# A change to a kernel

A Trainium2 kernel in raw Bass for eight cores. Each change is traced through the code before it is run; then its result is given, and at the end why.

## The inputs

From the reference program:

~~~python
D_MODEL = 1024
BATCH = 8
SEQ = 2048
DEPTH = 2
DEC_BATCH = 128
DEC_SEQ = 8
PAST_LEN = 16384
N_META = 16
D_CONV = D_MODEL
CONV_W = 31
D_POOL = D_MODEL
POOL_WINDOWS = (2, 4, 8, 16)
N_POOL_GROUPS = len(POOL_WINDOWS)
POOL_GC = D_POOL // N_POOL_GROUPS
POOL_MAX = max(POOL_WINDOWS)
D_FF = ((8 * D_MODEL // 3 + 127) // 128) * 128
FFN_CONV_W = 3
D_IN = 2 * D_CONV + D_POOL + 2 * D_MODEL
EPS = 1e-6
def setup_inputs(seed: int = 0) -> dict:
    key = jax.random.key(seed)
    ks = jax.random.split(key, 24)
    f32 = jnp.float32
    nrm = lambda k, shape, s: (jax.random.normal(k, shape, f32) * s)
    return {
        "x_prompt": nrm(ks[0], (BATCH, SEQ, D_MODEL), 1.0),
        "x_sample": nrm(ks[1], (DEC_BATCH, DEC_SEQ, D_MODEL), 1.0),
        "state_conv": nrm(ks[2], (DEPTH, DEC_BATCH, CONV_W - 1, D_CONV), 0.5),
        "state_pool": nrm(ks[3], (DEPTH, DEC_BATCH, POOL_MAX - 1, D_POOL), 1.0),
        "state_ffn": nrm(ks[4], (DEPTH, DEC_BATCH, FFN_CONV_W - 1, 2 * D_FF), 1.0),
        "meta_tokens": nrm(ks[5], (N_META, D_MODEL), 1.0),
        "norm1_g": 1.0 + nrm(ks[6], (DEPTH, D_MODEL), 0.02),
        "w_in": nrm(ks[7], (DEPTH, D_MODEL, D_IN), D_MODEL ** -0.5),
        "conv_dw": nrm(ks[8], (DEPTH, CONV_W, D_CONV), CONV_W ** -0.5),
        "conv_b": nrm(ks[9], (DEPTH, D_CONV), 0.02),
        "ln_g": 1.0 + nrm(ks[10], (DEPTH, D_CONV), 0.02),
        "ln_b": nrm(ks[11], (DEPTH, D_CONV), 0.02),
        "w_conv_out": nrm(ks[12], (DEPTH, D_CONV, D_MODEL), D_CONV ** -0.5),
        "w_pool": nrm(ks[13], (DEPTH, N_POOL_GROUPS, POOL_GC, POOL_GC), POOL_GC ** -0.5),
        "pool_scale": 1.0 + nrm(ks[14], (DEPTH, D_POOL), 0.02),
        "w_out": nrm(ks[15], (DEPTH, D_MODEL, D_MODEL), D_MODEL ** -0.5),
        "norm2_g": 1.0 + nrm(ks[16], (DEPTH, D_MODEL), 0.02),
        "w_up": nrm(ks[17], (DEPTH, D_MODEL, 2 * D_FF), D_MODEL ** -0.5),
        "ffn_dw": nrm(ks[18], (DEPTH, FFN_CONV_W, 2 * D_FF), FFN_CONV_W ** -0.5),
        "w_down": nrm(ks[19], (DEPTH, D_FF, D_MODEL), D_FF ** -0.5),
        "final_g": 1.0 + nrm(ks[20], (D_MODEL,), 0.02),
    }
~~~

## The kernel

This version passes the check below. Parts that the changes do not touch are left out, as marked.

~~~python
import numpy as np
from contextlib import ExitStack
import concourse.bass as bass
import concourse.mybir as mybir
from concourse.bass_utils import run_bass_kernel_spmd
F32 = mybir.dt.float32
BF16 = mybir.dt.bfloat16
AF = mybir.ActivationFunctionType
ALU = mybir.AluOpType
D = 1024
NCH = 8
SEQ = 2048
NMETA = 16
NSEQ = 16
DSEQ = 8
NS = NSEQ * DSEQ
NTOK = NMETA + SEQ + NS
DEPTH = 2
DFF = 2816
NF = 22
# ... lines 21 to 26 stand in the diff
MAXT = 1168
V_N1G, V_CB, V_LNG, V_LNB, V_PS, V_N2G, V_FG = 0, 2, 4, 6, 8, 10, 12
NVEC = 13
class Seg:
    def __init__(self, kind, lo, n, pc):
        self.kind, self.lo, self.n, self.pc = kind, lo, n, pc
class Tile:
    def __init__(self, idx, lo, n, segs):
        self.idx, self.lo, self.n, self.segs = idx, lo, n, segs
class Group:
    def __init__(self, idx, p0, pw, has_s):
        self.idx, self.p0, self.pw, self.has_s = idx, p0, pw, has_s
        self.first, self.last = idx == 0, has_s
        self.tg = pw + (NS if has_s else 0)
        self.tiles = [Tile(i, 512 * i, 512, [Seg("P", 512 * i, 512, 0)]) for i in range(pw // 512)]
        lo = 512 * (pw // 512)
        segs = [Seg("P", lo, pw - lo, 0)] if lo < pw else []
# ... lines 44 to 48 left out
        self.end = self.nt - 1
GROUPS = [Group(0, 0, 1024, False), Group(1, 1024, 1040, True)]
class Sig:
    def __init__(self, handle, name, old, step=1):
        self.sem, self.name, self.step = handle, name, step
        self.at = old.at if old else {}
        self.known, self.count = bool(old), 0
    def hit(self, key):
        self.count += self.step
        self.at[key] = self.count
        return self.sem
class Engine:
    def __init__(self, eng):
        self.e, self.seen = eng, {}
    def wait_ge(self, sig, key):
        v = sig.at[key] if sig.known else sig.at.get(key, 0)
# ... lines 65 to 73 stand in the diff
        self.es = es = ExitStack()
        self.old = old
        di = lambda name, shape: nc.dram_tensor(name, shape, F32, kind="ExternalInput").ap()
        do = lambda name, shape: nc.dram_tensor(name, shape, F32, kind="ExternalOutput").ap()
        a = self.ap = {}
        a["tokens"] = di("tokens", [128, NCH * NTOK])
# ... lines 80 to 97 left out
        a["ncs_old"] = do("ncs_old", [DEPTH, NSEQ, 22, D])
        a["nps_old"] = do("nps_old", [DEPTH, NSEQ, 7, D])
        a["ncs"] = do("ncs", [DEPTH, 128, NCH * NS])
        a["nps"] = do("nps", [DEPTH, 128, NCH * NS])
        a["nfs"] = do("nfs", [DEPTH, 128, 2 * NF * 2 * NSEQ])
        sb = lambda name, shape, dt=BF16: es.enter_context(nc.sbuf_tensor(name, shape, dt))
        self.bank = [es.enter_context(nc.psum_tensor(f"bank{i}", [128, 512], F32)) for i in range(8)]
        self.wslot = [sb(f"wslot{i}", [128, 8, 256]) for i in range(NSLOT)]
        self.ident = sb("ident", [128, 128], F32)
# ... lines 107 to 115 stand in the diff
        self.fw = [sb(f"fw{l}", [128, 2 * NF, 3], F32) for l in range(DEPTH)]
        self.hista = [sb(f"hista{l}", [128, NCH, 30]) for l in range(DEPTH)]
        self.histz = [sb(f"histz{l}", [128, NCH, 15]) for l in range(DEPTH)]
        self.histf = [sb(f"histf{l}", [128, 2 * NF, 2]) for l in range(DEPTH)]
        self.sffn = sb("sffn", [128, 2 * NF, 2 * NSEQ])
        self.x = sb("x", [128, NCH, MAXT], F32)
        self.h = sb("h", [128, NCH, MAXT])
        self.sq = [sb(f"sq{i}", [128, 512]) for i in range(3)]
        self.f = [sb(f"f{i}", [128, 512], F32) for i in range(4)]
        self.awid = awid = 30 + 1040 + NSEQ * 38
        with ExitStack() as one:
            self.cs = one.enter_context(nc.sbuf_tensor("cs", [128, NCH, MAXT], BF16))
            with ExitStack() as four:
                self.shift = [four.enter_context(nc.sbuf_tensor("shift0", [128, 4, self.awid], BF16))]
            self.pm = one.enter_context(nc.sbuf_tensor("pm", [128, NCH, MAXT], BF16))
            self.sconv = one.enter_context(nc.sbuf_tensor("sconv", [128, NCH, NSEQ * 30], BF16))
            self.spool = one.enter_context(nc.sbuf_tensor("spool", [128, NCH, NSEQ * 15], BF16))
        self.act = sb("act", [128, NF, MAXT])
        zwid, fwid = 15 + 1040 + NSEQ * 23, 2 + 1040 + NSEQ * 10
        with ExitStack() as two:
            sbt = lambda name, shape, dt=BF16: two.enter_context(nc.sbuf_tensor(name, shape, dt))
            self.vext = [sbt(f"vext{i}", [128, fwid]) for i in range(2)]
            self.gext = [sbt(f"gext{i}", [128, fwid]) for i in range(2)]
# ... lines 139 to 145 stand in the diff
            self.shift.append(five.enter_context(nc.sbuf_tensor("shift1", [128, 4, awid], BF16)))
        self.lnA = sb("lnA", [128, MAXT], F32)
        self.lnB = sb("lnB", [128, MAXT], F32)
        self.lz = [sb("lz0", [128, 512], F32)]
        self.lnrest = sb("lnrest", [128, 4 * awid - 4 * MAXT - 1024])
        with ExitStack() as six:
# ... lines 152 to 158 stand in the diff
        self.aext = [b[:, 3:] for b in self.aful]
        self.lsg = [sb(f"lsg{i}", [128, 512], F32) for i in range(3)]
        self.lz += [sb(f"lz{i}", [128, 512], F32) for i in (1, 2)]
        was = old.s if old else {}
        self.s = {n: Sig(es.enter_context(nc.semaphore(f"s_{n}")), n, was.get(n)) for n in SIGS}
        dma = lambda n: Sig(es.enter_context(nc.semaphore(n)), n, was.get(n), 16)
# ... lines 165 to 171 left out
        self.pool, self.sp = Engine(nc.gpsimd), Engine(nc.sync)
        self.plan = weight_plan(a)
        self.wi = {tag: i for i, (tag, _, _) in enumerate(self.plan)}
        self.bk = old.bk if old else {}
def weight_plan(a):
    plan = []
    for G in GROUPS:
        for l in range(DEPTH):
            g = G.idx
            win, wup, wdn = a["w_in"][l], a["w_up"][l], a["w_down"][l]
# ... lines 182 to 191 stand in the diff
            for q in range(4):
                plan.append((("wo", g, l, q), a["w_out"][l, q], 8))
            for q in range(11):
                plan.append((("uv", g, l, q), wup[q], 8))
                plan.append((("ug", g, l, q), wup[11 + q], 8))
# ... lines 197 to 201 left out
def xcols(G, t):
    lo = NCH * (G.p0 + t.lo)
    return slice(lo, lo + NCH * t.n)
def sview(t, G, H):
    w = H + DSEQ
    return t[:, H + G.pw:H + G.pw + NSEQ * w].rearrange("p (s w) -> p s w", w=w)
def ext(t, G, H, seg, back):
    if seg.kind == "P":
        lo = H + seg.lo - back
        return t[:, lo:lo + seg.n]
    return sview(t, G, H)[:, :, H - back:H - back + DSEQ]
def cols(b, seg):
    v = b[:, seg.pc:seg.pc + seg.n]
    return v if seg.kind == "P" else v.rearrange("p (s t) -> p s t", t=DSEQ)
def tails(G, t, H):
    out = []
    for seg in t.segs if G.last else []:
        if seg.kind == "P":
            lo = max(seg.lo, G.pw - H)
            if seg.lo + seg.n > lo:
                out.append((0, seg.pc + lo - seg.lo, seg.lo + seg.n - lo, lo - (G.pw - H)))
        else:
            out.append((1, seg.pc, seg.n, 0))
    return out
# ... lines 226 to 232 left out
def pe_program(K):
    nc, pe, S, bk = K.nc, K.pe, K.s, K.bk
    freed = {}
    ring = [0]
    def take(name):
        b = ring[0] % NRING
        ring[0] += 1
        bk[name] = b
        return b
# ... lines 242 to 251 left out
    def weight(*tag):
        i = K.wi[tag]
        pe.wait_ge(K.wload[i % NSLOT], i)
        return K.wslot[i % NSLOT]
    def dense(b, w, cc, src, t, sig, key, nkc=8):
        for kc in range(nkc):
            ins = nc.tensor.matmul(K.bank[b][:, 0:t.n], lhsT=w[:, kc, 128 * cc:128 * (cc + 1)], rhs=src[:, kc, t.lo:t.lo + t.n],
                                   start=(kc == 0), stop=(kc == nkc - 1))
        ins.then_inc(S[sig].hit(key), 1)
    pe.wait_ge(S["const"], "all")
    for G in GROUPS:
        g = G.idx
        for l in range(DEPTH):
            norm("n1", G, l)
            def conv(c):
                r, w = K.shift[c % 2], K.dcv[c % 2]
                pe.wait_ge(S["dcv"], (g, l, c))
                for t in G.tiles:
                    i = (g, l, c, t.idx)
                    b = take(("cv",) + i)
                    if b in freed:
                        pe.wait_ge(*freed[b])
                    pe.wait_ge(K.rin[c % 2], (g, l, c))
                    for seg in t.segs:
                        for j in range(CJ):
                            for q in range(4):
                                ins = nc.tensor.matmul(cols(K.bank[b][32 * q:32 * q + 32, :], seg), lhsT=w[:, 4 * j + q, :],
                                                       rhs=ext(r[:, q, :], G, 30, seg, 4 * j), start=(j == 0), stop=(j == CJ - 1))
                    ins.then_inc(S["cv"].hit(i), 1)
                    freed[b] = (S["cs"], i)
            for q in range(4):
                wa, wg = weight("za", g, l, q), weight("zg", g, l, q)
# ... lines 284 to 301 left out
            def ln_sums():
                u = hook[0] - 2
                hook[0] += 1
                if sum_unit(G, u):
                    t, c = sum_unit(G, u)
                    i = (g, l, t.idx, c)
                    if c == 0 and t.idx > 0:
                        pe.wait_ge(S["lna"], (g, l, t.idx - 1))
                    elif c == 0 and "ln" in freed:
                        pe.wait_ge(*freed["ln"])
                        pe.wait_ge(*freed["bank6"])
                    elif c == 0:
                        pe.wait_ge(*freed["bank6"])
                    pe.wait_ge(S["cs"], (g, l, c, t.idx))
                    nc.tensor.matmul(K.bank[6][:, 0:t.n], lhsT=K.onesD[:, :], rhs=K.cs[:, c, t.lo:t.lo + t.n],
                                     start=(c == 0), stop=(c == NCH - 1))
                    pe.wait_ge(S["lsq"], i)
                    nc.tensor.matmul(K.bank[7][:, 0:t.n], lhsT=K.onesD[:, :], rhs=K.sq[sq_slot(K, ("ln",) + i)][:, 0:t.n],
# ... lines 320 to 372 stand in the diff
                for cc in range(2):
                    for t in G.tiles:
                        i = (g, l, 2 * q + cc, t.idx)
                        b = take(("wco",) + i)
                        if b in freed:
                            pe.wait_ge(*freed[b])
                        pe.wait_ge(S["cso"], (g, l, t.idx, NCH - 1))
# ... lines 380 to 386 left out
            for q in range(4):
                wo = weight("wo", g, l, q)
# ... lines 389 to 399 left out
            def gate_conv(f, t):
# ... lines 401 to 407 left out
                for seg in t.segs:
                    for k in range(3):
                        ins = nc.tensor.matmul(cols(K.bank[b], seg), lhsT=K.d3[f % 2][:, k, :], rhs=ext(K.gext[f % 2], G, 2, seg, 2 - k),
# ... lines 411 to 413 left out
            for q in range(11):
                wv, wg = weight("uv", g, l, q), weight("ug", g, l, q)
# ... lines 416 to 451 left out
def act_program(K):
    nc, act, S, bk = K.nc, K.act_e, K.s, K.bk
# ... lines 454 to 487 left out
    for G in GROUPS:
        g = G.idx
        for l in range(DEPTH):
            norm("n1", G, l)
            def conv_out(c):
                for t in G.tiles:
                    i = (g, l, c, t.idx)
                    act.wait_ge(S["cv"], i)
                    nc.scalar.activation(out=K.cs[:, c, t.lo:t.lo + t.n], in_=K.bank[bk.get(("cv",) + i, 0)][:, 0:t.n], func=AF.Identity,
                                         bias=K.vecs[:, c, V_CB + l:V_CB + l + 1]).then_inc(S["cs"].hit(i), 1)
# ... lines 498 to 509 left out
            def ln_work():
                u = hook[0]
                hook[0] += 1
                if sum_unit(G, u):
                    t, c = sum_unit(G, u)
                    act.wait_ge(S["cs"], (g, l, c, t.idx))
                    square(("ln", g, l, t.idx, c), K.cs[:, c, t.lo:t.lo + t.n], t.n, "lsq")
                for t in G.tiles:
                    i = (g, l, t.idx)
                    if u == ab_hook(G, t.idx):
                        act.wait_ge(S["ls"], i + (NCH - 1,))
                        if sds:
                            act.wait_ge(S["rs"], sds[-1])
                        if t.idx > 0:
                            act.wait_ge(S["lna"], (g, l, t.idx - 1))
                        nc.scalar.activation(out=K.f[0][:, 0:t.n], in_=K.bank[6][:, 0:t.n], func=AF.Square).then_inc(S["lm2"].hit(i), 1)
                        act.wait_ge(S["lvar"], i)
                        nc.scalar.activation(out=K.f[0][:, 0:t.n], in_=K.f[1][:, 0:t.n], func=AF.Sqrt,
                                             bias=K.epsc[:, 0:1]).then_inc(S["lsd"].hit(i), 1)
                j = u - apply_hook(G, 0)
                if 0 <= j < NCH * G.nt:
                    ln_apply(j)
            def ln_apply(j):
# ... lines 533 to 535 left out
                if j == 0:
                    act.wait_ge(S["cv"], (g, l, NCH - 1, G.end))
# ... lines 538 to 540 left out
                act.wait_ge(S["lu2"], i)
                u_ = K.f[1 + j % 3]
                gc, bc = K.vecs[:, c, V_LNG + l:V_LNG + l + 1], K.vecs[:, c, V_LNB + l:V_LNB + l + 1]
                nc.scalar.activation(out=K.lsg[k % 3][:, 0:t.n], in_=u_[:, 0:t.n], func=AF.Sigmoid, scale=gc, bias=bc)
                nc.scalar.activation(out=K.lz[k % 3][:, 0:t.n], in_=u_[:, 0:t.n], func=AF.Identity, scale=gc,
                                     bias=bc).then_inc(S["lz"].hit(i), 1)
                lsgs.append((S["cso"], i))
# ... lines 548 to 586 stand in the diff
                        bk[("sg", "b") + i] = s
# ... lines 588 to 593 stand in the diff
                for t in G.tiles:
                    i = (g, l, d, t.idx)
                    act.wait_ge(S["ga"], i)
                    s = sg_take()
                    bk[("sg", "c") + i] = s
                    nc.scalar.activation(out=K.sg[s][:, 0:t.n], in_=K.bank[bk.get(("ga",) + i, 0)][:, 0:t.n],
                                         func=AF.Sigmoid).then_inc(S["sgc"].hit(i), 1)
# ... lines 601 to 617 left out
            for f in range(NF):
                for t in G.tiles:
# ... lines 620 to 625 left out
                    for x, side, fc in ((K.vext[f % 2], "uv", f), (K.gext[f % 2], "ug", NF + f)):
# ... lines 627 to 634 left out
                        for seg in t.segs:
                            ins = nc.scalar.activation(out=ext(x, G, 2, seg, 0), in_=cols(b, seg), func=AF.Copy)
                        ins.then_inc(S["vx" if side == "uv" else "gx"].hit(i), 1)
                        if side == "uv":
# ... lines 639 to 642 left out
                            nc.scalar.activation(out=K.acc[k % 4][:, 0:t.n], in_=b[:, 0:t.n], func=AF.Identity,
                                                 scale=K.fw[l][:, f, 2:3]).then_inc(S["av"].hit(i), 1)
# ... lines 645 to 650 left out
def dve_program(K):
    nc, dve, S, bk = K.nc, K.dve, K.s, K.bk
    def norm(kind, G, l, v):
        for t in G.tiles:
            i = (kind, G.idx, l, t.idx)
            dve.wait_ge(S["sd"], i)
            if hns:
                dve.wait_ge(*hns[-1])
            nc.vector.reciprocal(out=K.f[1][:, 0:t.n], in_=K.f[0][:, 0:t.n]).then_inc(S["rs"].hit(i), 1)
            dve.wait_ge(S["rs"], i)
            for c in range(NCH):
                x = K.x[:, c, t.lo:t.lo + t.n]
                sig, key = ("yf", (G.idx, t.idx, c)) if kind == "fin" else ("hn", i + (c,))
                nc.vector.scalar_tensor_tensor(out=x if kind == "fin" else K.h[:, c, t.lo:t.lo + t.n], in0=x, scalar=K.vecs[:, c, v:v + 1],
                                               in1=K.f[1][:, 0:t.n], op0=ALU.mult, op1=ALU.mult).then_inc(S[sig].hit(key), 1)
            hns.append((S[sig], key))
    def fill(G, buf, H, hist, state, sig, key):
        if G.first:
            ins = nc.vector.memset(buf[:, 0:H], 0.0)
        else:
            ins = nc.vector.tensor_copy(out=buf[:, 0:H], in_=hist)
# ... lines 672 to 684 stand in the diff
            if l == 0:
                for t in G.tiles:
                    dve.wait_ge(K.xin[t.idx], g)
            if G.has_s:
                dve.wait_ge(S["stin"], ("p", l))
# ... lines 690 to 693 left out
            for c in range(NCH):
                ae = K.aext[c % 2]
                if c == 0 and (g, l) != (0, 0):
                    pg, pl_ = (g, l - 1) if l else (g - 1, DEPTH - 1)
                    dve.wait_ge(S["cso"], (pg, pl_, GROUPS[pg].end, NCH - 1))
                if c > 1:
                    dve.wait_ge(S["cv"], (g, l, c - 2, G.end))
# ... lines 701 to 710 left out
                for t in G.tiles:
# ... lines 712 to 717 left out
                    for seg in t.segs:
                        ins = nc.vector.tensor_tensor(out=ext(ae, G, 30, seg, 0), in0=cols(ba, seg), in1=cols(s, seg), op=ALU.mult)
# ... lines 720 to 722 left out
                    nc.vector.tensor_copy(out=K.hista[l][:, c, :], in_=ae[:, G.pw:G.pw + 30]).then_inc(S["sha"].hit((g, l, c)), 1)
            hook = [0]
            def ln_work():
                u = hook[0]
                hook[0] += 1
                for t in G.tiles:
                    i = (g, l, t.idx)
                    if u == ab_hook(G, t.idx):
                        A, B = K.lnA[:, t.lo:t.lo + t.n], K.lnB[:, t.lo:t.lo + t.n]
                        dve.wait_ge(S["lm2"], i)
                        dve.wait_ge(S["ls"], i + (NCH - 1,))
                        dve.wait_ge(*hns[-1])
                        if t.idx > 0:
                            dve.wait_ge(S["lsd"], (g, l, t.idx - 1))
                        nc.vector.tensor_tensor(out=K.f[1][:, 0:t.n], in0=K.bank[7][:, 0:t.n], in1=K.f[0][:, 0:t.n],
                                                op=ALU.subtract).then_inc(S["lvar"].hit(i), 1)
                        dve.wait_ge(S["lsd"], i)
                        nc.vector.reciprocal(out=A, in_=K.f[0][:, 0:t.n]).then_inc(S["lu"].hit(("A",) + i), 1)
                        dve.wait_ge(S["lu"], ("A",) + i)
                        nc.vector.scalar_tensor_tensor(out=B, in0=K.bank[6][:, 0:t.n], scalar=-1.0, in1=A, op0=ALU.mult,
                                                       op1=ALU.mult).then_inc(S["lna"].hit(i), 1)
                j = u - apply_hook(G, 0)
                if 0 <= j < NCH * G.nt:
                    t, c = G.tiles[j // NCH], j % NCH
                    i = (g, l, t.idx, c)
                    dve.wait_ge(S["lna"], (g, l, t.idx))
                    if j >= 3:
                        t3, c3 = G.tiles[(j - 3) // NCH], (j - 3) % NCH
                        dve.wait_ge(S["lz"], (g, l, t3.idx, c3))
                    elif j == 0:
                        dve.wait_ge(S["lna"], (g, l, G.end))
                    u_ = K.f[1 + j % 3]
                    nc.vector.tensor_tensor(out=u_[:, 0:t.n], in0=K.cs[:, c, t.lo:t.lo + t.n], in1=K.lnA[:, t.lo:t.lo + t.n],
                                            op=ALU.mult).then_inc(S["lu"].hit(i), 1)
                    dve.wait_ge(S["lu"], i)
                    nc.vector.tensor_tensor(out=u_[:, 0:t.n], in0=u_[:, 0:t.n], in1=K.lnB[:, t.lo:t.lo + t.n],
                                            op=ALU.add).then_inc(S["lu2"].hit(i), 1)
                j -= 2
                if 0 <= j < NCH * G.nt:
                    t, c = G.tiles[j // NCH], j % NCH
                    i = (g, l, t.idx, c)
                    k = bk.get(("ls",) + i, 0)
# ... lines 765 to 808 stand in the diff
                        nc.vector.scalar_tensor_tensor(out=K.pm[:, d, t.lo:t.lo + t.n], in0=K.bank[bk.get(("wp",) + i, 0)][:, 0:t.n],
                                                       scalar=K.vecs[:, d, V_PS + l:V_PS + l + 1],
                                                       in1=K.sg[bk.get(("sg", "b") + i, 0)][:, 0:t.n], op0=ALU.mult,
                                                       op1=ALU.mult).then_inc(S["pm"].hit(i), 1)
            while hook[0] < apply_hook(G, NCH * G.nt) + 2:
                ln_work()
            for d in range(NCH):
                for t in G.tiles:
                    i = (g, l, d, t.idx)
                    dve.wait_ge(S["wco"], i)
                    dve.wait_ge(S["sgc"], i)
                    s, pm = K.sg[bk.get(("sg", "c") + i, 0)][:, 0:t.n], K.pm[:, d, t.lo:t.lo + t.n]
                    nc.vector.tensor_tensor(out=s, in0=K.bank[bk.get(("wco",) + i, 0)][:, 0:t.n], in1=s, op=ALU.mult).then_inc(S["gam"].hit(i), 1)
                    dve.wait_ge(S["gam"], i)
                    dve.wait_ge(S["pm"], i)
                    nc.vector.tensor_tensor(out=pm, in0=s, in1=pm, op=ALU.add).then_inc(S["gat"].hit(i), 1)
# ... lines 825 to 829 left out
                    nc.vector.tensor_tensor(out=x, in0=K.bank[bk.get(("wo",) + i, 0)][:, 0:t.n], in1=x, op=ALU.add).then_inc(S["xo"].hit(i), 1)
# ... lines 831 to 843 left out
            for f in range(NF):
# ... lines 845 to 858 left out
                for t in G.tiles:
# ... lines 860 to 863 left out
                    for k, sig in ((1, "vt1"), (0, "vt")):
                        for seg in t.segs:
                            ins = nc.vector.scalar_tensor_tensor(out=cols(a, seg), in0=ext(ve, G, 2, seg, 2 - k), scalar=K.fw[l][:, f, k:k + 1],
                                                                 in1=cols(a, seg), op0=ALU.mult, op1=ALU.add)
                        ins.then_inc(S[sig].hit(i), 1)
                        if k == 1:
                            dve.wait_ge(S["vt1"], i)
# ... lines 871 to 873 left out
                if not G.last:
                    dve.wait_ge(S["vx"], (g, l, f, G.end))
                    dve.wait_ge(S["gx"], (g, l, f, G.end))
                    nc.vector.tensor_copy(out=K.histf[l][:, f, :], in_=ve[:, G.pw:G.pw + 2])
                    nc.vector.tensor_copy(out=K.histf[l][:, NF + f, :], in_=ge[:, G.pw:G.pw + 2]).then_inc(S["shf"].hit((g, l, f)), 1)
            gate(*late)
            for d in range(NCH):
                for t in G.tiles:
                    i = (g, l, d, t.idx)
                    x = K.x[:, d, t.lo:t.lo + t.n]
                    dve.wait_ge(S["dn"], i)
# ... lines 885 to 891 stand in the diff
    P_.memset(K.ident[:], 0.0).then_inc(S["const"].hit("zero"), 1)
    pool.wait_ge(S["const"], "zero")
    P_.affine_select(out=K.ident[:], in_=K.ident[:], pattern=[[-1, 128]], compare_op=ALU.not_equal, fill=1.0, base=0,
                     channel_multiplier=1).then_inc(S["const"].hit("ident"), 1)
    pool.wait_ge(S["const"], "ident")
    P_.tensor_copy(out=K.identb[:], in_=K.ident[:])
# ... lines 898 to 911 stand in the diff
        if i >= NSLOT:
            kind, g, l, q = K.plan[i - NSLOT][0][0:4]
            pool.wait_ge(S[kind], (g, l, 2 * q + 1, GROUPS[g].end))
        P_.dma_start(out=K.wslot[i % NSLOT][:, 0:nkc, :].rearrange("p c n -> p (c n)"),
                     in_=src[:, 0:256 * nkc]).then_inc(K.wload[i % NSLOT].hit(i), 16)
    for i, (tag, _, _) in enumerate(K.plan):
        kind, g, l, q = tag[0:4]
        if i == 2:
            pool.wait_ge(K.xin[0], 0)
        if (kind, q) == ("zg", 1) and GROUPS[g].has_s:
            pg, pl_ = (g, l - 1) if l else (g - 1, DEPTH - 1)
            if pg >= 0:
                pool.wait_ge(S["dn"], (pg, pl_, NCH - 1, GROUPS[pg].end))
            P_.dma_start(out=K.sconv[:].rearrange("p c n -> p (c n)"), in_=K.ap["state_conv"][l]).then_inc(S["stin"].hit(("c", l)), 16)
            P_.dma_start(out=K.spool[:].rearrange("p c n -> p (c n)"), in_=K.ap["state_pool"][l]).then_inc(S["stin"].hit(("p", l)), 16)
            P_.dma_start(out=K.sffn[:].rearrange("p c n -> p (c n)"), in_=K.ap["state_ffn"][l]).then_inc(S["sfin"].hit(l), 16)
        load_weight(i)
def sp_program(K):
    nc, sp, S, a = K.nc, K.sp, K.s, K.ap
# ... lines 931 to 943 left out
    for G in GROUPS:
# ... lines 945 to 949 left out
        for l in range(DEPTH):
            if G.first:
                sp.wait_ge(S["glu"], (g, l, 0, G.end))
                nc.sync.dma_start(out=a["ncs_old"][l], in_=a["old_conv"][l]).then_inc(S["scopy"].hit(("c", l)), 16)
                nc.sync.dma_start(out=a["nps_old"][l], in_=a["old_pool"][l]).then_inc(S["scopy"].hit(("p", l)), 16)
            for c in range(NCH):
                if c > 1:
                    sp.wait_ge(S["cv"], (g, l, c - 2, G.end))
                sp.wait_ge(S["fha"], (g, l, c))
                sp.wait_ge(S["glu"], (g, l, c, G.end))
                for q in range(4):
                    for sh in range(4):
                        nc.sync.dma_start(out=K.shift[c % 2][32 * sh:32 * sh + 32, q, 0:wid],
                                          in_=K.aful[c % 2][32 * q:32 * q + 32, 3 - sh:3 - sh + wid]).then_inc(K.rin[c % 2].hit((g, l, c)), 16)
# ... lines 964 to 970 stand in the diff
                nc.sync.dma_start(out=a["nfp"][l], in_=v3(K.tailF[0][:])).then_inc(S["fout"].hit(("nfp", l)), 16)
                nc.sync.dma_start(out=a["nfs"][l], in_=v3(K.tailF[1][:])).then_inc(S["fout"].hit(("nfs", l)), 16)
        for t in G.tiles:
            sp.wait_ge(S["yf"], (g, t.idx, NCH - 1))
            nc.sync.dma_start(out=a["y"][:, xcols(G, t)].rearrange("p (c n) -> p c n", n=t.n), in_=K.x[:, :, t.lo:t.lo + t.n]
                              ).then_inc(K.yout[t.idx].hit(g), 16)
    sp.wait_ge(S["scopy"], ("p", DEPTH - 1))
    sp.wait_ge(S["mout"], ("nps", DEPTH - 1))
    sp.wait_ge(S["fout"], ("nfs", DEPTH - 1))
    for t in GROUPS[-1].tiles:
        sp.wait_ge(K.yout[t.idx], GROUPS[-1].idx)
def emit(old=None):
# ... lines 983 to 989 stand in the diff
    K.es.close()
    return K
def build():
    return emit(emit(None)).nc
def kernel(x_prompt, x_sample, state_conv, state_pool, state_ffn, meta_tokens,
# ... lines 995 to 1011 left out
    vecs = np.stack([norm1_g[0], norm1_g[1], conv_b[0], conv_b[1], ln_g[0], ln_g[1], ln_b[0], ln_b[1],
# ... lines 1013 to 1015 left out
    wp = f(w_pool).reshape(DEPTH, 4, 2, 128, 256).transpose(0, 1, 3, 2, 4).reshape(DEPTH, 4, 128, 512)
# ... lines 1017 to 1021 left out
    tiles = [(G.p0 + t.lo, t.n) for G in GROUPS for t in G.tiles]
    xp, xs, sc, sp, sf, mt = f(x_prompt), f(x_sample), f(state_conv), f(state_pool), f(state_ffn), f(meta_tokens)
# ... lines 1024 to 1050 left out
~~~

## The check

Each version is built for the chip and then run in the instruction-level simulator with its race detector on. The run must end, and the outputs must be finite and agree with the reference within bounds. A version can fail by a data race, a semaphore race, a deadlock, NaN or inf, wrong values, a read of memory that it has not written, or a refusal by the build. The simulator fills memory that was never written with NaN and refuses most reads of bytes that still belong to an earlier tile.

## Change 1, to the kernel above

~~~diff
--- before.py
+++ after.py
@@ -21,6 +21,7 @@
 CW = 31
 CJ = 8
 PWIN = (2, 4, 8, 16)
+PSTEPS = (("z", 3), ("z", 2), ("g", 3), ("z", 1), ("g", 2), ("z", 0), ("g", 1), ("g", 0))
 EPS = 1e-6
 NSLOT = 6
 NRING = 6
@@ -65,9 +66,9 @@
         if v > self.seen.get(sig.name, 0):
             self.e.wait_ge(sig.sem, v)
             self.seen[sig.name] = v
-SIGS = ("const zsq za zg cv zp pc wp gb wco ga wo ls uv ug gc dn "
-        "sq sd sga cs zx pb sgb sgc lsq lm2 lsd lz av gx vx gl "
-        "rs hn fha sha glu fhz shz lvar lna lu lu2 cso et pbf pm gat xo mask dcv d3 fhf shf vt1 vt am xd yf gam").split()
+SIGS = ("const zsq za zg cv zp wp gb wco ga wo ls uv ug gc dn "
+        "sq sd sga cs zx sgb sgc lsq lm2 lsd lz av gx vx gl "
+        "rs hn fha sha glu fhz shz lvar lna lu lu2 cso et pb ps pm gat xo mask dcv d3 fhf shf vt1 vt am xd yf gam").split()
 class P:
     def __init__(self, old=None):
         self.nc = nc = bass.Bass("TRN2", target_bir_lowering=False)
@@ -107,9 +108,8 @@
         self.identb = sb("identb", [128, 128])
         self.onesD = sb("onesD", [128, 128])
         self.epsc = sb("epsc", [128, 1], F32)
-        self.pd = [[sb(f"pd{g}{i}", [128, 128]) for i in range(2)] for g in range(4)]
         self.rr = [sb(f"rr{g}", [128, 16], F32) for g in range(4)]
-        self.rm1 = [sb(f"rm1{g}", [128, 16], F32) for g in range(4)]
+        self.wsum = [sb(f"wsum{i}", [128, 528], F32) for i in range(2)]
         self.vecs = sb("vecs", [128, NCH, NVEC], F32)
         self.cw = [sb(f"cw{l}", [128, NCH, CJ * 4], F32) for l in range(DEPTH)]
         self.mask = sb("mask", [128, 32])
@@ -139,7 +139,7 @@
             self.acc = [sbt(f"acc{i}", [128, 512], F32) for i in range(4)]
             self.gl = [sbt(f"gl{i}", [128, 512], F32) for i in range(3)]
             self.d3 = [sbt(f"dg{i}", [128, 3, 128]) for i in range(2)]
-        self.zext = [sb(f"zext{i}", [128, zwid]) for i in range(2)]
+        self.zext = [sb(f"zext{i}", [128, zwid]) for i in range(4)]
         self.pbuf = sb("pbuf", [128, 2, MAXT])
         self.sg = [sb(f"sg{i}", [128, 512], F32) for i in range(3)]
         with ExitStack() as five:
@@ -152,7 +152,7 @@
             self.tailF = [six.enter_context(nc.sbuf_tensor(f"tailF{i}", [128, 2 * NF, n], F32)) for i, n in enumerate((2, 2 * NSEQ))]
         self.tailA = [sb(f"tailA{i}", [128, NCH, n], F32) for i, n in enumerate((30, NS))]
         self.tailP = [sb(f"tailP{i}", [128, NCH, n], F32) for i, n in enumerate((15, NS))]
-        self.et = [sb(f"et{i}", [128, 16], F32) for i in range(2)]
+        self.et = [sb("et0", [128, 16], F32)]
         with ExitStack() as three:
             self.aful = [three.enter_context(nc.sbuf_tensor(f"aext{i}", [128, 3 + awid], BF16)) for i in range(2)]
             self.dcv = [three.enter_context(nc.sbuf_tensor(f"dcv{i}", [128, CJ * 4, 32], BF16)) for i in range(2)]
@@ -182,10 +182,12 @@
             for q in range(4):
                 plan.append((("za", g, l, q), win[q], 8))
                 plan.append((("zg", g, l, q), win[4 + q], 8))
-            for q in range(4):
-                plan.append((("zp", g, l, q), win[8 + q], 8))
-                plan.append((("wp", g, l, q), a["w_pool"][l, q], 2))
-                plan.append((("gb", g, l, q), win[16 + q], 8))
+            for step, q in PSTEPS:
+                if step == "z":
+                    plan.append((("zp", g, l, q), win[8 + q], 8))
+                else:
+                    plan.append((("gb", g, l, q), win[16 + q], 8))
+                    plan.append((("wp", g, l, q), a["w_pool"][l, q], 2))
             for q in range(4):
                 plan.append((("wco", g, l, q), a["w_conv_out"][l, q], 8))
                 plan.append((("ga", g, l, q), win[12 + q], 8))
@@ -320,53 +322,38 @@
                                      start=(c == 0), stop=(c == NCH - 1)).then_inc(S["ls"].hit(i), 1)
                     if t.idx == G.end and c == NCH - 1:
                         freed["ln"] = freed["bank6"] = (S["lna"], (g, l, t.idx))
-            for q in range(4):
-                win = PWIN[q]
-                wz = weight("zp", g, l, q)
+            for step, q in PSTEPS:
+                if step == "z":
+                    wz = weight("zp", g, l, q)
+                    for cc in range(2):
+                        for t in G.tiles:
+                            i = (g, l, 2 * q + cc, t.idx)
+                            b = take(("zp",) + i)
+                            if b in freed:
+                                pe.wait_ge(*freed[b])
+                            dense(b, wz, cc, K.h, t, "zp", i)
+                            freed[b] = (S["zx"], i)
+                            ln_sums()
+                    if q == 3:
+                        conv(NCH - 1)
+                    continue
+                wg, wp = weight("gb", g, l, q), weight("wp", g, l, q)
                 for cc in range(2):
                     for t in G.tiles:
                         i = (g, l, 2 * q + cc, t.idx)
-                        b = take(("zp",) + i)
+                        b = take(("gb",) + i)
                         if b in freed:
                             pe.wait_ge(*freed[b])
-                        dense(b, wz, cc, K.h, t, "zp", i)
-                        freed[b] = (S["zx"], i)
+                        dense(b, wg, cc, K.h, t, "gb", i)
+                        freed[b] = (S["sgb"], i)
                         ln_sums()
-                if q == 0:
-                    conv(NCH - 1)
-                for cc in range(2):
-                    pe.wait_ge(S["fhz"], (g, l, 2 * q + cc))
-                    for t in G.tiles:
-                        i = (g, l, 2 * q + cc, t.idx)
-                        b = take(("pc",) + i)
-                        if b in freed:
-                            pe.wait_ge(*freed[b])
-                        pe.wait_ge(S["zx"], i)
-                        for seg in t.segs:
-                            for j in range(win):
-                                ins = nc.tensor.matmul(cols(K.bank[b], seg), lhsT=K.pd[q][0 if j == 0 else 1][:, :],
-                                                       rhs=ext(K.zext[cc], G, 15, seg, j), start=(j == 0), stop=(j == win - 1))
-                        ins.then_inc(S["pc"].hit(i), 1)
-                        freed[b] = (S["pbf"], i) if G.first and t.idx == 0 else (S["pb"], i)
-                        ln_sums()
-                wp, wg = weight("wp", g, l, q), weight("gb", g, l, q)
-                for cc in range(2):
-                    for t in G.tiles:
-                        i = (g, l, 2 * q + cc, t.idx)
                         b = take(("wp",) + i)
                         if b in freed:
                             pe.wait_ge(*freed[b])
                         for c2 in range(2):
                             pe.wait_ge(S["pb"], (g, l, 2 * q + c2, t.idx))
-                            if G.first and t.idx == 0:
-                                pe.wait_ge(S["pbf"], (g, l, 2 * q + c2, t.idx))
                         dense(b, wp, cc, K.pbuf, t, "wp", i, nkc=2)
                         freed[b] = (S["pm"], i)
-                        b = take(("gb",) + i)
-                        if b in freed:
-                            pe.wait_ge(*freed[b])
-                        dense(b, wg, cc, K.h, t, "gb", i)
-                        freed[b] = (S["sgb"], i)
                         ln_sums()
             for q in range(4):
                 wc, wg = weight("wco", g, l, q), weight("ga", g, l, q)
@@ -548,39 +535,25 @@
             if G.last and l > 0:
                 act.wait_ge(S["mout"], ("nps", l - 1))
                 act.wait_ge(S["fout"], ("nfs", l - 1))
-            for q in range(4):
+            for step, q in PSTEPS:
                 for cc in range(2):
                     for t in G.tiles:
                         c = 2 * q + cc
                         i = (g, l, c, t.idx)
                         ln_work()
-                        act.wait_ge(S["zp"], i)
-                        bz = K.bank[bk.get(("zp",) + i, 0)]
-                        if q > 0:
-                            act.wait_ge(S["pc"], (g, l, c - 2, G.end))
-                            if not G.last:
-                                act.wait_ge(S["shz"], (g, l, c - 2))
-                            if G.first:
-                                act.wait_ge(S["pbf"], (g, l, c - 2, 0))
-                        for kind, pl, m, tl in tails(G, t, 15):
-                            nc.scalar.activation(out=K.tailP[kind][:, c, tl:tl + m], in_=bz[:, pl:pl + m], func=AF.Copy)
-                        for seg in t.segs:
-                            ins = nc.scalar.activation(out=ext(K.zext[cc], G, 15, seg, 0), in_=cols(bz, seg), func=AF.Copy)
-                        ins.then_inc(S["zx"].hit(i), 1)
-                if q == 0:
-                    conv_out(NCH - 1)
-                for cc in range(2):
-                    for t in G.tiles:
-                        i = (g, l, 2 * q + cc, t.idx)
-                        ln_work()
-                        act.wait_ge(S["pc"], i)
-                        if q > 0:
-                            act.wait_ge(S["wp"], (g, l, 2 * q - 1, t.idx))
-                        nc.scalar.activation(out=K.pbuf[:, cc, t.lo:t.lo + t.n], in_=K.bank[bk.get(("pc",) + i, 0)][:, 0:t.n],
-                                             func=AF.Copy).then_inc(S["pb"].hit(i), 1)
-                for cc in range(2):
-                    for t in G.tiles:
-                        i = (g, l, 2 * q + cc, t.idx)
+                        if step == "z":
+                            act.wait_ge(S["zp"], i)
+                            bz = K.bank[bk.get(("zp",) + i, 0)]
+                            if q < 2:
+                                act.wait_ge(S["pb"], (g, l, c + 4, G.end))
+                                if not G.last:
+                                    act.wait_ge(S["shz"], (g, l, c + 4))
+                            for kind, pl, m, tl in tails(G, t, 15):
+                                nc.scalar.activation(out=K.tailP[kind][:, c, tl:tl + m], in_=bz[:, pl:pl + m], func=AF.Copy)
+                            for seg in t.segs:
+                                ins = nc.scalar.activation(out=ext(K.zext[c % 4], G, 15, seg, 0), in_=cols(bz, seg), func=AF.Copy)
+                            ins.then_inc(S["zx"].hit(i), 1)
+                            continue
                         ln_work()
                         act.wait_ge(S["gb"], i)
                         s = sg_take()
@@ -588,6 +561,8 @@
                         nc.scalar.activation(out=K.sg[s][:, 0:t.n], in_=K.bank[bk.get(("gb",) + i, 0)][:, 0:t.n],
                                              func=AF.Sigmoid).then_inc(S["sgb"].hit(i), 1)
                         sgs.append((S["pm"], i))
+                if (step, q) == ("z", 3):
+                    conv_out(NCH - 1)
             while hook[0] < apply_hook(G, NCH * G.nt):
                 ln_work()
             for d in range(NCH):
@@ -672,13 +647,17 @@
         if G.has_s:
             ins = nc.vector.tensor_copy(out=sview(buf, G, H)[:, :, 0:H], in_=state.rearrange("p (s r) -> p s r", r=H))
         ins.then_inc(S[sig].hit(key), 1)
-    hns = []
+    hns, wsums = [], []
     dve.wait_ge(S["const"], "all")
     for q in range(4):
         ins = nc.vector.tensor_copy(out=K.mask[32 * q:32 * q + 32, :], in_=K.ident[32 * q:32 * q + 32, 32 * q:32 * q + 32])
     ins.then_inc(S["mask"].hit("all"), 1)
     dve.wait_ge(S["mask"], "all")
     dve.wait_ge(S["pin"], "all")
+    for d in range(NCH):
+        ps = K.vecs[:, d, V_PS:V_PS + DEPTH]
+        nc.vector.tensor_scalar(out=ps, in0=ps, scalar1=1.0 / PWIN[d // 2], scalar2=None, op0=ALU.mult).then_inc(S["et"].hit(("scale", d)), 1)
+    dve.wait_ge(S["et"], ("scale", NCH - 1))
     for G in GROUPS:
         g = G.idx
         for l in range(DEPTH):
@@ -765,44 +744,84 @@
                     dve.wait_ge(S["lz"], i)
                     nc.vector.tensor_tensor(out=K.cs[:, c, t.lo:t.lo + t.n], in0=K.lz[k][:, 0:t.n], in1=K.lsg[k][:, 0:t.n],
                                             op=ALU.mult).then_inc(S["cso"].hit(i), 1)
-            for q in range(4):
-                for cc in range(2):
-                    c = 2 * q + cc
-                    if q > 0:
-                        dve.wait_ge(S["pc"], (g, l, c - 2, G.end))
-                        if not G.last:
-                            dve.wait_ge(S["shz"], (g, l, c - 2))
-                        if G.first:
-                            dve.wait_ge(S["pbf"], (g, l, c - 2, 0))
-                    if g > 0:
-                        dve.wait_ge(S["shz"], (g - 1, l, c))
-                    fill(G, K.zext[cc], 15, K.histz[l][:, c, :], K.spool[:, c, :], "fhz", (g, l, c))
-                    for t in G.tiles:
-                        ln_work()
-                    if not G.last:
-                        dve.wait_ge(S["zx"], (g, l, c, G.end))
-                        nc.vector.tensor_copy(out=K.histz[l][:, c, :], in_=K.zext[cc][:, G.pw:G.pw + 15]).then_inc(S["shz"].hit((g, l, c)), 1)
+            def window(q, cc, t):
+                i, win = (g, l, 2 * q + cc, t.idx), PWIN[q]
+                z = K.zext[(2 * q + cc) % 4]
+                dve.wait_ge(S["zx"], i)
+                dve.wait_ge(S["fhz"], (g, l, 2 * q + cc))
+                if t.idx > 0:
+                    dve.wait_ge(S["zx"], (g, l, 2 * q + cc, t.idx - 1))
+                if q < 3:
+                    dve.wait_ge(S["wp"], (g, l, 2 * q + 3, t.idx))
+                for seg in t.segs:
+                    out = cols(K.pbuf[:, cc, t.lo:t.lo + t.n], seg)
+                    if win == 2:
+                        ins = nc.vector.tensor_tensor(out=out, in0=ext(z, G, 15, seg, 1), in1=ext(z, G, 15, seg, 0), op=ALU.subtract)
+                        continue
+                    if wsums:
+                        dve.wait_ge(S["ps"], wsums[-1])
+                    src, step, n = z, 1, 0
+                    while step < win:
+                        early = win - 2 * step
+                        dst = K.wsum[n % 2]
+                        if seg.kind == "P":
+                            o = dst[:, 0:seg.n + early]
+                            if step == 1:
+                                a, b = (z[:, 15 + seg.lo - early - k:15 + seg.lo + seg.n - k] for k in (0, 1))
+                            else:
+                                a, b = src[:, step:step + seg.n + early], src[:, 0:seg.n + early]
+                        else:
+                            w = DSEQ + early
+                            o = dst[:, 0:NSEQ * w].rearrange("p (s w) -> p s w", w=w)
+                            if step == 1:
+                                a, b = (sview(z, G, 15)[:, :, 15 - early - k:23 - k] for k in (0, 1))
+                            else:
+                                v = src[:, 0:NSEQ * (w + step)].rearrange("p (s w) -> p s w", w=w + step)
+                                a, b = v[:, :, step:step + w], v[:, :, 0:w]
+                        key = i + (seg.kind, step)
+                        nc.vector.tensor_tensor(out=o, in0=a, in1=b, op=ALU.add).then_inc(S["ps"].hit(key), 1)
+                        dve.wait_ge(S["ps"], key)
+                        src, step, n = dst, 2 * step, n + 1
+                    total = src[:, 0:seg.n] if seg.kind == "P" else src[:, 0:NS].rearrange("p (s w) -> p s w", w=DSEQ)
+                    ins = nc.vector.scalar_tensor_tensor(out=out, in0=ext(z, G, 15, seg, 0), scalar=-float(win), in1=total, op0=ALU.mult,
+                                                         op1=ALU.add)
+                    wsums.append(key)
+                if G.first and t.idx == 0:
+                    ins.then_inc(S["et"].hit(i), 1)
+                    dve.wait_ge(S["et"], i)
+                    if win == 2:
+                        ins = nc.vector.memset(K.pbuf[:, cc, 0:1], 0.0)
+                    else:
+                        nc.vector.tensor_tensor(out=K.et[0][:, 0:15], in0=total[:, 0:15], in1=K.rr[q][:, 0:15],
+                                                op=ALU.mult).then_inc(S["et"].hit(i + ("m",)), 1)
+                        dve.wait_ge(S["et"], i + ("m",))
+                        ins = nc.vector.scalar_tensor_tensor(out=K.pbuf[:, cc, 0:15], in0=z[:, 15:30], scalar=-float(win), in1=K.et[0][:, 0:15],
+                                                             op0=ALU.mult, op1=ALU.add)
+                ins.then_inc(S["pb"].hit(i), 1)
+            for step, q in PSTEPS:
+                if step == "z":
+                    for cc in range(2):
+                        c = 2 * q + cc
+                        if q < 2 and not G.last:
+                            dve.wait_ge(S["shz"], (g, l, c + 4))
+                        if g > 0:
+                            dve.wait_ge(S["shz"], (g - 1, l, c))
+                        fill(G, K.zext[c % 4], 15, K.histz[l][:, c, :], K.spool[:, c, :], "fhz", (g, l, c))
+                        for t in G.tiles:
+                            ln_work()
+                    continue
                 for cc in range(2):
                     for t in G.tiles:
-                        i = (g, l, 2 * q + cc, t.idx)
-                        ln_work()
-                        if G.first and t.idx == 0:
-                            dve.wait_ge(S["zx"], i)
-                            dve.wait_ge(S["pc"], i)
-                            dve.wait_ge(S["pb"], i)
-                            if pbfs:
-                                dve.wait_ge(S["pbf"], pbfs[-1])
-                            nc.vector.tensor_tensor(out=K.et[0][:, 0:15], in0=K.zext[cc][:, 15:30], in1=K.rm1[q][:, 0:15], op=ALU.mult)
-                            nc.vector.tensor_tensor(out=K.et[1][:, 0:15], in0=K.bank[bk.get(("pc",) + i, 0)][:, 0:15], in1=K.rr[q][:, 0:15],
-                                                    op=ALU.mult).then_inc(S["et"].hit(i), 1)
-                            dve.wait_ge(S["et"], i)
-                            nc.vector.tensor_tensor(out=K.pbuf[:, cc, 0:15], in0=K.et[0][:, 0:15], in1=K.et[1][:, 0:15],
-                                                    op=ALU.add).then_inc(S["pbf"].hit(i), 1)
-                            pbfs.append(i)
+                        window(q, cc, t)
+                    if not G.last:
+                        c = 2 * q + cc
+                        dve.wait_ge(S["zx"], (g, l, c, G.end))
+                        nc.vector.tensor_copy(out=K.histz[l][:, c, :], in_=K.zext[c % 4][:, G.pw:G.pw + 15]).then_inc(S["shz"].hit((g, l, c)), 1)
                 for cc in range(2):
                     for t in G.tiles:
                         d = 2 * q + cc
                         i = (g, l, d, t.idx)
+                        ln_work()
                         ln_work()
                         dve.wait_ge(S["wp"], i)
                         dve.wait_ge(S["sgb"], i)
@@ -885,7 +904,6 @@
                     nc.vector.tensor_tensor(out=x, in0=K.bank[bk.get(("dn",) + i, 0)][:, 0:t.n], in1=x, op=ALU.add).then_inc(S["xd"].hit(i), 1)
             dve.wait_ge(S["xd"], (g, l, NCH - 1, G.end))
         norm("fin", G, 0, V_FG)
-pbfs = []
 def pool_program(K):
     nc, pool, S = K.nc, K.pool, K.s
     P_ = nc.gpsimd
@@ -898,14 +916,10 @@
     P_.memset(K.onesD[:], 1.0 / D)
     P_.memset(K.epsc[:], EPS)
     for g, win in enumerate(PWIN):
-        P_.tensor_scalar(out=K.pd[g][0][:], in0=K.ident[:], scalar1=1.0 / win - 1.0, scalar2=None, op0=ALU.mult)
-        P_.tensor_scalar(out=K.pd[g][1][:], in0=K.ident[:], scalar1=1.0 / win, scalar2=None, op0=ALU.mult)
-        P_.memset(K.rr[g][:], 1.0)
-        P_.memset(K.rm1[g][:], 0.0).then_inc(S["const"].hit(("r", g)), 1)
+        P_.memset(K.rr[g][:], 1.0).then_inc(S["const"].hit(("r", g)), 1)
         pool.wait_ge(S["const"], ("r", g))
         for t in range(win - 1):
             P_.memset(K.rr[g][:, t:t + 1], float(win) / (t + 1))
-            P_.memset(K.rm1[g][:, t:t + 1], float(win) / (t + 1) - 1.0)
     P_.memset(K.epsc[:], EPS).then_inc(S["const"].hit("all"), 1)
     def load_weight(i):
         tag, src, nkc = K.plan[i]
@@ -964,7 +978,7 @@
             if G.last:
                 nc.sync.dma_start(out=a["ncp"][l], in_=v3(K.tailA[0][:])).then_inc(S["mout"].hit(("ncp", l)), 16)
                 nc.sync.dma_start(out=a["ncs"][l], in_=v3(K.tailA[1][:])).then_inc(S["mout"].hit(("ncs", l)), 16)
-                sp.wait_ge(S["zx"], (g, l, NCH - 1, G.end))
+                sp.wait_ge(S["zx"], (g, l, 1, G.end))
                 nc.sync.dma_start(out=a["npp"][l], in_=v3(K.tailP[0][:])).then_inc(S["mout"].hit(("npp", l)), 16)
                 nc.sync.dma_start(out=a["nps"][l], in_=v3(K.tailP[1][:])).then_inc(S["mout"].hit(("nps", l)), 16)
                 sp.wait_ge(S["gx"], (g, l, NF - 1, G.end))
@@ -983,7 +997,6 @@
     K = P(old)
     pe_program(K)
     act_program(K)
-    pbfs.clear()
     dve_program(K)
     pool_program(K)
     sp_program(K)
~~~

### Trace

1. The diff, hunk by hunk.
 - `PSTEPS` orders the pool branch as z3, z2, g3, z1, g2, z0, g1, g0.
 - `SIGS` drops `pc` and `pbf`, adds `ps`, and moves `pb` to the DVE row.
 - `pd` and `rm1` go. `wsum` appears (2 × [128,528] F32), `zext` grows to 4, `et` shrinks to 1.
 - `weight_plan` follows `PSTEPS`, with gb before wp.
 - PE loses the window matmuls, and gb/wp run per (cc, t).
 - ACT writes `zext[c % 4]`, then the gate sigmoids; the pbuf copy goes.
 - DVE scales the `V_PS` vectors by 1/win and gains `window`.
 - Pool drops the `pd`/`rm1` setup. SP waits zx channel 1. The `pbfs` list goes.

2. Weight order. Plan and PE both run z, or gb then wp, in `PSTEPS` order. The slot-reuse wait keys on `(g, l, 2*q+1, end)` of zp, gb and wp, each incremented by PE. The prefetch trigger `("zg", 1)` is untouched, so this closes.

3. Signal order. ACT hits zx for channels 6,7,4,5,2,3,0,1, so the last is channel 1 and `sp.wait_ge(S["zx"], (g, l, 1, G.end))` covers every `tailP` write. DVE alone hits pb and shz, in the same order on every pass.

4. Do zext slots collide? Channels 6,7 use slots 2,3; 4,5 use 0,1; 2,3 use 2,3; 0,1 use 0,1. For q<2 ACT waits pb of c+4, plus shz of c+4 when the group is not last. On DVE, the fill for z1 follows the pm loop of g3, whose wp waits imply pb of both halves and every tile. For q≥2 in the next layer, ACT waits zp; PE issued that after waiting pb of the earlier layer. The slots close.

5. Deadlock? DVE: fills 6,7,4,5, windows of g3, then pm. PE: gb and wp for (cc, t), with wp waiting pb. ACT can produce zx for 6,7,4,5 without waiting on g3. The windows of g3 wait on zx, fhz and DVE's own ps and et only. Then z1 on ACT needs pb 6,7, already available. For g2, window waits wp of `2*q+3 = 7`, which PE issues in g3. Gate sigmoids recycle sg slots through pm, which needs wp and sgb; PE places gb before its wp. No cycle appears in the printed lines.

6. Window arithmetic, q=3, prompt segment lo=0, n=512. Step 1: early 14, reads columns 0..527 of z, writes 526 of 528 columns. Step 2: 522; step 4: 514; step 8: 512, in wsum[1]. For samples the widths are 22, 20, 16, 8, at most 352 columns, with matching views. The 144-column tile runs P (16) and S (128) in turn. `z1 - z0` is right for win 2.

7. Start of sequence. Tile 0 of group 0 waits et, multiplies total by `rr` = win/(t+1), subtracts win·z; for win 2 it writes 0 at column 0. The scale 1/win is folded into `V_PS`, and channel chunk d//2 picks the right window. Values agree.

8. pbuf reuse. wp of channel 2q+3 at tile t is the last reader of that tile's columns for the preceding pool group, and window waits for it. For g3 in a later layer, the DVE already waited wp of q=0 in its pm loop. Closed.

9. Keyword of the new calls. The two new `scalar_tensor_tensor` calls write `scalar1=`, where all printed earlier ones write `scalar=`. The builder's signature is not printed, so a refusal here is possible but not established.

10. wsum reuse. Which instruction last reads a wsum buffer, and what holds the next write? The guard is `if wsums: dve.wait_ge(S["ps"], wsums[-1])`, and `wsums.append(key)` stores the key of the last add. That add was already waited by `dve.wait_ge(S["ps"], key)`. `Engine.wait_ge` emits a wait only if `v > self.seen.get(sig.name, 0)`, so the guard emits nothing. Outside tile 0 of group 0, the real last reader is the closing `scalar_tensor_tensor` with `in1=total`, which increments pb, or nothing for the first of two segments.

11. Trips by window. win 16 ends in wsum[1]: the next window's first add goes to wsum[0] and is waited before wsum[1] is written. win 4 also ends in wsum[1]. win 8 takes steps 1, 2, 4, so n % 2 = 0, 1, 0 and its total lies in wsum[0]. The next window's first add writes wsum[0] at once. Take group 0, q=2, cc=0, t=1: the closing instruction reads wsum[0] and increments pb. Next come a zx wait, the histz copy, then cc=1, t=0 with waits on zx, fhz, wp and the empty ps wait. None of these waits for the reader. In group 1, tile 2, the S segment's first add directly follows the P segment's reader, which has no increment at all.

12. Does the DVE order that by itself? The Trainium skill on VectorE says the drain between operations is a start-to-start gap, not a data-visibility fence, measured there for read-after-write; for this write-after-read it gives no ordering guarantee. The kernel guarded the same shape before: `dve.wait_ge(*hns[-1])` before rewriting f[1], and the removed `pbf` wait before rewriting `et`. Tile 0 of group 0 escapes through its et waits; the other q=2 tiles do not.

13. Remaining places. `et[0]` is rewritten only after later ps waits on the same queue. Added SBUF is two zext and two wsum buffers, against eight `pd`, four `rm1` and one `et` removed: zext is 15+1040+368 = 1423 columns, 2846 bytes each, so about 5692 + 4224 − 2368 bytes net; the base total cannot be formed from the printed lines.

14. Weighing. Arithmetic, slots and semaphore order hold. The unordered reuse of wsum[0] in the win 8 group follows from printed lines on every schedule and should be reported as a data race on SBUF. The `scalar1=` keyword would stop the build earlier if refused, and stays the main alternative. The forecast is a data race.

Verdict before the run: it fails with a data race (chance of passing: 24 in 100).

### Result

The version was refused by the build.

~~~text
AssertionError: ran out of SBUF while allocating tensor dcv1 (dt.bfloat16[128, 32, 32]); need 2048B, have 1536B (base=227808, top=229344)
  line 1048, in kernel: nc = build()
  line 1006, in build: return emit(emit(None)).nc
  line 997, in emit: K = P(old)
  line 158, in __init__: self.dcv = [three.enter_context(nc.sbuf_tensor(f"dcv{i}", [128, CJ * 4, 32], BF16)) for i in range(2)]
~~~

## Trying a fix

The build stops at `dcv1`: it needs 2048 bytes per partition, and between base 227808 and top 229344 only 1536 remain, 512 too few. The change added two `zext` buffers, about 5.7 KB, and `wsum`, 2 × 528 × 4 = 4224 bytes, and removed far less. A repair must find 512 bytes. Space exists: stack `one` ends holding `cs` and `pm` (18688 each), `sconv` (7680) and `spool` (3840), 48896 bytes, under `act` of 51392. A 2112-byte `wsum0` fits in the 2496 spare bytes, and its use never overlaps that of `act`. Trace step 11's fault is also real: a win 8 total in `wsum[0]` is overwritten with no wait for its reader, since `wsums` holds an already awaited add. The guard must name that reader's count.

~~~diff
--- before.py
+++ after.py
@@ -110,5 +110,4 @@
         self.epsc = sb("epsc", [128, 1], F32)
         self.rr = [sb(f"rr{g}", [128, 16], F32) for g in range(4)]
-        self.wsum = [sb(f"wsum{i}", [128, 528], F32) for i in range(2)]
         self.vecs = sb("vecs", [128, NCH, NVEC], F32)
         self.cw = [sb(f"cw{l}", [128, NCH, CJ * 4], F32) for l in range(DEPTH)]
@@ -131,5 +130,7 @@
             self.sconv = one.enter_context(nc.sbuf_tensor("sconv", [128, NCH, NSEQ * 30], BF16))
             self.spool = one.enter_context(nc.sbuf_tensor("spool", [128, NCH, NSEQ * 15], BF16))
+            self.wsum = [one.enter_context(nc.sbuf_tensor("wsum0", [128, 528], F32))]
         self.act = sb("act", [128, NF, MAXT])
+        self.wsum.append(sb("wsum1", [128, 528], F32))
         zwid, fwid = 15 + 1040 + NSEQ * 23, 2 + 1040 + NSEQ * 10
         with ExitStack() as two:
@@ -760,5 +761,5 @@
                         continue
                     if wsums:
-                        dve.wait_ge(S["ps"], wsums[-1])
+                        dve.wait_ge(*wsums[-1])
                     src, step, n = z, 1, 0
                     while step < win:
@@ -786,5 +787,8 @@
                     ins = nc.vector.scalar_tensor_tensor(out=out, in0=ext(z, G, 15, seg, 0), scalar=-float(win), in1=total, op0=ALU.mult,
                                                          op1=ALU.add)
-                    wsums.append(key)
+                    if seg is not t.segs[-1]:
+                        key = i + (seg.kind, "read")
+                        ins.then_inc(S["ps"].hit(key), 1)
+                        wsums.append((S["ps"], key))
                 if G.first and t.idx == 0:
                     ins.then_inc(S["et"].hit(i), 1)
@@ -799,4 +803,5 @@
                                                              op0=ALU.mult, op1=ALU.add)
                 ins.then_inc(S["pb"].hit(i), 1)
+                wsums.append((S["pb"], i))
             for step, q in PSTEPS:
                 if step == "z":
~~~

Moving `wsum0` frees 2112 bytes, so `dcv1` fits with 1600 left; `lsg` and the later `lz` need 10240 bytes, less than the closed `aful` and `dcv` took. The new overlap is ordered: DVE waits `wp`, which follows every `pb`, before the feed-forward part writes `act`, and waits every `dn` before the next windows. The guard now waits for each reader of a total. Left-out lines of the reordered hooks could still hide a deadlock or race, the main risk. Chance of passing: 77 in 100.

The patched version passed the check.

The run confirms that the patched version fits SBUF and that the simulator with its race detector accepts it; it was not run on a chip. This run tests the move of `wsum0` and the new guard together, not apart. The patch cures the shortage, keeps the whole change and gives up only spare bytes under `act`. The guard also waits where the total lies in `wsum[1]`, slightly more order than needed.

## Why change 1 failed

Every buffer live at an allocation must fit under the top, and a closed `ExitStack` gives its bytes back only to what is allocated after it; the message and the printed allocations in `P.__init__` show both. Before the change, the free bytes sufficed. The Trainium skill's SBUF page leaves about 208 KiB beside the DMA descriptor scratch; the printed shapes live at `dcv1`, itself included, already sum to 213136 bytes.

On a chip. The build refuses this version, so no program exists and nothing reaches a chip.

The trace in hindsight. Step 13 went wrong. It counted the net growth rightly but said "the base total cannot be formed from the printed lines". The allocations in `P.__init__` are printed in the kernel or in the diff hunks. An extra 7548 bytes called for that sum, since the build allocates before anything runs.

Step 9 is false: the new calls write `scalar=-float(win)`, and among the added lines `scalar1=` occurs only in the `tensor_scalar` scaling of `V_PS`. Step 6 is off by one: the first add reads columns 0..526 of `z`. Its widths for steps 2 and 4 are also wrong: `early` is 12 and 8 there, so they are 524 and 520, not 522 and 514.

Steps 10 to 12 hold in the main. Step 12 overstates with "the other q=2 tiles do not": the last reader at cc=1 increments a `pb` that the following `wp` waits need, so it escapes too. That gap is not run in this version; the patched version does not have it. Step 14 ranked it first although the refused build comes earlier.

To carry over. When a change adds long-lived SBUF buffers to a kernel that overlays allocations by closed stacks, sum the live bytes at the allocation where they peak, descriptor scratch included, before tracing any order. That need not be the last one: here the peak is at `dcv1`, before `lsg` and the later `lz`.
